# A change to a kernel

A Trainium2 kernel in Tile for eight cores. Each change is traced through the code before it is run; then its result is given, and at the end why.

## The inputs

From the reference program:

~~~python
D_MODEL = 1024
BATCH = 1
SEQ = 512
DEPTH = 2
N_META = 16
D_CONV = D_MODEL
CONV_WIDTH = 31
D_RWKV = D_MODEL
HEAD_SIZE = 64
N_RWKV_HEADS = D_RWKV // HEAD_SIZE
RANK_W = 64
RANK_A = 64
RANK_G = 128
D_FF = 2816
LN_EPS = 1e-5
GN_EPS = 64e-5
ALPHA = (2 * DEPTH) ** 0.25
BETA = (8 * DEPTH) ** -0.25
RWKV_COLS = 3 * D_RWKV + RANK_W + RANK_A + RANK_G
N_IN = 2 * D_CONV + RWKV_COLS + 2 * D_MODEL
kernel_name = "hybrid_conformer_rwkv7_macaron_deepnorm"
_drawn_inputs = setup_float32
def setup_float32(seed: int = 0) -> dict:
    key = jax.random.key(0)
    ks = iter(jax.random.split(key, 40))
    nrm = lambda shape, s: jax.random.normal(next(ks), shape, jnp.float32) * s
    gain = lambda shape: 1.0 + nrm(shape, 0.02)
    D, F, Ld = D_MODEL, D_FF, DEPTH
    return {
        "x": nrm((BATCH, SEQ, D), 1.0),
        "meta_tokens": nrm((N_META, D), 1.0),
        "ln1_g": gain((Ld, D)), "ln1_b": nrm((Ld, D), 0.02),
        "ffn1_wg": nrm((Ld, D, F), D ** -0.5),
        "ffn1_wu": nrm((Ld, D, F), D ** -0.5),
        "ffn1_wd": nrm((Ld, F, D), F ** -0.5 * BETA),
        "w_in": nrm((Ld, D, N_IN), D ** -0.5),
        "time_mix": jax.random.uniform(next(ks), (Ld, RWKV_COLS), jnp.float32),
        "conv_w": nrm((Ld, CONV_WIDTH, D_CONV), CONV_WIDTH ** -0.5),
        "conv_b": nrm((Ld, D_CONV), 0.02),
        "conv_ln_g": gain((Ld, D_CONV)), "conv_ln_b": nrm((Ld, D_CONV), 0.02),
        "conv_wo": nrm((Ld, D_CONV, D), D_CONV ** -0.5),
        "w0": jax.random.uniform(next(ks), (Ld, D_RWKV), jnp.float32, -6.0, 1.0),
        "w_up": nrm((Ld, RANK_W, D_RWKV), 0.5 * RANK_W ** -0.5),
        "a0": nrm((Ld, D_RWKV), 0.1),
        "a_up": nrm((Ld, RANK_A, D_RWKV), RANK_A ** -0.5),
        "g_up": nrm((Ld, RANK_G, D_RWKV), RANK_G ** -0.5),
        "k_k": 0.85 + nrm((Ld, D_RWKV), 0.02),
        "k_a": gain((Ld, D_RWKV)),
        "r_k": nrm((Ld, N_RWKV_HEADS, HEAD_SIZE), 0.1),
        "lnx_g": gain((Ld, D_RWKV)), "lnx_b": nrm((Ld, D_RWKV), 0.02),
        "rwkv_wo": nrm((Ld, D_RWKV, D), D_RWKV ** -0.5),
        "w_out": nrm((Ld, D, D), D ** -0.5 * BETA),
        "ln2_g": gain((Ld, D)), "ln2_b": nrm((Ld, D), 0.02),
        "ffn2_wg": nrm((Ld, D, F), D ** -0.5),
        "ffn2_wu": nrm((Ld, D, F), D ** -0.5),
        "ffn2_wd": nrm((Ld, F, D), F ** -0.5 * BETA),
        "ln3_g": gain((Ld, D)), "ln3_b": nrm((Ld, D), 0.02),
    }
def setup_float32(seed=0):
    import zlib
    import numpy as np
    out = dict(_drawn_inputs(seed))
    spreads = {}
    factors = {'conv_b': 8.0,
     'conv_ln_g': 8.0,
     'conv_ln_b': 8.0,
     'w_up': 8.0,
     'a0': 8.0,
     'k_k': 8.0,
     'k_a': 8.0,
     'lnx_g': 8.0,
     'lnx_b': 8.0}
    for name, (base, spread) in spreads.items():
        noise = np.random.default_rng([zlib.crc32(name.encode()), seed]).standard_normal(out[name].shape)
        drawn = base * np.exp(spread * noise) if base else spread * noise
        out[name] = __import__('jax').numpy.asarray(drawn.astype(out[name].dtype))
    for name, factor in factors.items():
        out[name] = (out[name] * factor).astype(out[name].dtype)
    return out
def setup_inputs():
    return {k: jnp.asarray(v).astype(jnp.bfloat16) for k, v in setup_float32(0).items()}
~~~

## The kernel

This version passes the check below. Parts that the changes do not touch are left out, as marked.

~~~python
import math
import ml_dtypes
import numpy as np
import concourse.bass as bass
from concourse import mybir
AF = mybir.ActivationFunctionType
ALU = mybir.AluOpType
BF = mybir.dt.bfloat16
F32 = mybir.dt.float32
I32 = mybir.dt.int32
G8 = [list(range(8))]
AX = ("core_a", "core_b", "hbm")
P = 128
D = 1024
KT = 8
FS = 352
NTOK = 528
META = 16
C = 88
PIECES = [(0, 264), (264, 264)]
ALPHA = 4.0 ** 0.25
# ... lines 22 to 28 stand in the diff
    s = {}
    for f in ("ffn1", "ffn2"):
# ... lines 31 to 39 left out
def _consts():
    cols = []
    off = {}
    def add(name, a):
        b = np.zeros((P, a.shape[1]), np.float32)
        b[: a.shape[0]] = a
        off[name] = (sum(x.shape[1] for x in cols), a.shape[1])
        cols.append(b)
    eye = np.eye(P)
    bd = np.kron(np.eye(2), np.ones((64, 64)))
    add("ident", eye)
    add("ones", np.full((P, P), 1.0 / D))
# ... lines 52 to 65 left out
    r = np.ones((P, max(t for _, t in PIECES)))
# ... lines 67 to 69 left out
def kernel(tc, ins, outs):
    nc = tc.nc
    V, S, T_, GP, SY = nc.vector, nc.scalar, nc.tensor, nc.gpsimd, nc.sync
# ... lines 73 to 75 left out
    from contextlib import ExitStack
    with ExitStack() as es:
        cp = es.enter_context(tc.sbuf_pool(name="cst", bufs=1))
# ... lines 79 to 81 left out
        def sb(shape, dt, tag, bufs=2):
            return sp.tile(shape, dt, name=tag, tag=tag, bufs=NBUF.get(tag, bufs))
        def big(rows, cols):
            return sp.tile([P, 2112], BF, name="big", tag="big", bufs=4)[:rows, :cols]
# ... lines 86 to 105 stand in the diff
        def K(name, rows=P):
            o, w = coff[name]
            return cst[:rows, o : o + w]
        def dma(out, in_, eng=None, after=None):
            i = (eng or SY).dma_start(out=out, in_=in_)
            if after is not None:
                tc.add_manual_dep(
                    i.ins, after.name,
                    mybir.DependencyInfo(mybir.DependencyClass.Sync, mybir.DependencyReason.DATA),
# ... lines 115 to 121 stand in the diff
                dma(cst[:], cdram[:, :])
        def later(key, out, in_):
            pend.append((key, lambda after: dma(out, in_, after=after)))
        def load_ffn(l, f):
            key = "ffn%d%s" % (l, f)
            alt = (l, f) == (1, "ffn1")
            gu = wp.tile([P, 2, KT, FS], BF, name="gu", tag="o_conv_wo" if alt else "gu", bufs=1)
            wg, wu = gu[:, 0], gu[:, 1]
            wd = wp.tile([P, 3, D], BF, name="wd", tag="o_rwkv_wo" if alt else "wd", bufs=1)
            for hf in range(2):
                for w, nm in ((wg, "_wg"), (wu, "_wu")):
                    k0 = 4 * hf
                    later(key, w[:, k0 : k0 + 4], ins[f + nm][l, k0 * P : (k0 + 4) * P].rearrange("(k p) f -> p k f", p=P))
            later(key, wd[:, 0:2, :], ins[f + "_wd"][l, 0:256].rearrange("(k p) f -> p k f", p=P))
            later(key, wd[:96, 2, :], ins[f + "_wd"][l, 256:352])
            ffnw[l, 0 if f == "ffn1" else 1] = (wg, wu, wd, key)
        SEC = [3072, 2048, 4096, 0, 1024, 5376, 6400]
        def load_mix(l):
            key = "mix%d" % l
            wi = wp.tile([P, 7, KT, P], BF, name="wi", tag="wi", bufs=1)
            wl = wp.tile([P, KT, 256], BF, name="wl", tag="wl", bufs=1)
            wup = wp.tile([P, P], BF, name="wup", tag="wup", bufs=1)
            gup = wp.tile([P, P], BF, name="gup", tag="gup", bufs=1)
            later(key, wl[:], ins["w_in"][l, :, 5120:5376].rearrange("(k p) f -> p k f", p=P))
            later(key, wup[0:64, :], ins["w_up"][l])
            later(key, wup[64:128, :], ins["a_up"][l])
            later(key, gup[:], ins["g_up"][l])
            for s, o in enumerate(SEC):
                later(key, wi[:, s], ins["w_in"][l, :, bass.ds(spid * P + o, P)].rearrange("(k p) f -> p k f", p=P))
            mixw[l] = (wi, wl, wup, gup, key)
        def load_out(l):
            key = "out%d" % l
            r = []
            for nm in ("conv_wo", "rwkv_wo", "w_out"):
                w = wp.tile([P, KT, D], BF, name="o_" + nm, tag="o_" + nm, bufs=1)
                v = ins[nm][l].rearrange("(k p) f -> p k f", p=P)
                for q in range(4):
                    later(key, w[:, 2 * q : 2 * q + 2, :], v[:, 2 * q : 2 * q + 2, :])
                r.append(w)
            outw[l] = (*r, key)
# ... lines 162 to 164 left out
        load_ffn(0, "ffn1")
        flush("ffn0ffn1")
        V.memset(vrB[:], 0.0)
        for j, nm in enumerate(("ln1_g", "ln1_b", "ln2_g", "ln2_b", "ln3_g", "ln3_b", "conv_ln_g", "conv_ln_b")):
            dma(vrA[16 * j : 16 * j + 16, :], ins[nm][:, :].rearrange("l (a b) -> (l a) b", b=P), GP)
        for j, nm in enumerate(("w0", "a0", "k_k", "k_a", "r_k", "lnx_g", "lnx_b", "conv_b")):
            src = ins[nm][:, :, :].rearrange("l h n -> l (h n)") if nm == "r_k" else ins[nm][:, :]
            dma(vrB[2 * j : 2 * j + 2, :], src, GP)
        for l in range(2):
            v = ins["time_mix"][l, 0:3072].rearrange("(s d) -> s d", d=D)
            dma(vrB[16 + 3 * l : 19 + 3 * l, :], v[:, bass.ds(gpid * P, P)], GP)
        dma(vrB[22:26, :], ins["time_mix"][:, 3072:3328].rearrange("l (a b) -> l a b", b=P), GP)
        dma(vrC[:], ins["conv_w"][:, :, :].rearrange("l t c -> (l t) c"), GP)
        load_mix(0)
        flush("mix0")
        h0T = wp.tile([P, KT, NTOK], BF, name="h0T", tag="o_rwkv_wo", bufs=1)
        def tr_in(src, rows, col):
            pt = ps(BF)
            for k in range(KT):
                T_.transpose(pt[:, k * P : k * P + rows], src[:rows, k * P : (k + 1) * P], K("ident")[:rows, :rows])
            v = pt[:].rearrange("p (k t) -> p k t", k=KT)[:, :, :rows]
            return v, h0T[:, :, col : col + rows]
        v, o = tr_in(xme, META, 0)
        V.tensor_copy(o, v)
        for j in range(4):
            v, o = tr_in(xin[:, j, :], P, META + j * P)
            if j % 2 == 0:
                V.tensor_copy(o, v)
            else:
                S.copy(o, v)
        vA = cp.tile([P, P], F32, name="vA")
        vB = cp.tile([P, 32], F32, name="vB")
        vC = cp.tile([P, 2, 4, 8], BF, name="vC")
        vD = cp.tile([P, 32], F32, name="vD")
        wcv = [cp.tile([P, 32, 32], BF, name="wcv%d" % l) for l in range(2)]
        def vecA(v, l):
            return vA[:, v * 16 + l * 8 : v * 16 + l * 8 + 8]
        NB = {n: j for j, n in enumerate(("w0", "a0", "k_k", "k_a", "r_k", "lnx_g", "lnx_b", "conv_b"))}
# ... lines 203 to 205 left out
        def vectors():
            pt = ps(BF)
            T_.transpose(pt[:, 0:P], vrA[:], K("ident"))
            V.tensor_copy(vA[:], pt[:, 0:P])
            pt = ps(BF)
            T_.transpose(pt[:, 0:32], vrB[:], K("ident")[:32, :32])
            V.tensor_copy(vB[:], pt[:, 0:32])
            V.tensor_scalar(vD[:, 0:4], vB[:, 0:4], scalar1=0.5, scalar2=None, op0=ALU.mult)
            V.tensor_scalar(vD[:, 4:6], vB[:, 6:8], scalar1=0.5, scalar2=None, op0=ALU.mult)
            V.tensor_scalar(vD[:, 6:8], vB[:, 6:8], scalar1=-0.5, scalar2=1.0, op0=ALU.mult, op1=ALU.add)
            V.tensor_scalar(vD[:, 16:26], vB[:, 16:26], scalar1=-1.0, scalar2=1.0, op0=ALU.mult, op1=ALU.add)
            pt = ps(BF)
            T_.transpose(pt[:, 0:62], vrC[:], K("ident")[:62, :62])
            cw = cp.tile([P, 2, 32], BF, name="cw")
            V.memset(cw[:], 0.0)
            V.tensor_scalar(cw[:, :, 0:31], pt[:, 0:62].rearrange("p (l t) -> p l t", l=2), scalar1=0.5, scalar2=None, op0=ALU.mult)
            for j in range(4):
                for g in range(4):
                    GP.tensor_copy(
                        vC[32 * j : 32 * j + 32, :, g, :],
                        cw[32 * g : 32 * g + 32, :, :].rearrange("p l (q j) -> p l q j", j=4)[:, :, :, j],
                    )
            for l in range(2):
                GP.tensor_tensor(
                    wcv[l][:],
                    K("eye4").unsqueeze(1).broadcast_to([P, 32, 32]),
                    vC[:, l].rearrange("p g q -> p (g q)").unsqueeze(2).broadcast_to([P, 32, 32]),
                    op=ALU.mult,
                )
        def rn(ap, n):
            return ap.rearrange("p (r n) -> p r n", n=n)
        def exchange(pi, out, in_, **kw):
            with tc.collective(replica_groups=G8, shared_outs=[out], sems=1, stream="p%d" % pi) as cc:
# ... lines 239 to 244 stand in the diff
            y = sb([P, N], F32, tag + "y", 3)[:rows]
            V.tensor_scalar(y.bitcast(I32), x.bitcast(I32), scalar1=-0.5, scalar2=1597463007.0, op0=ALU.mult, op1=ALU.add)
# ... lines 247 to 252 left out
        hs = [None] * len(PIECES)
        def norm(x, xb, n, l, gi, bi, out):
            mp = ps()
            for k in range(KT):
                T_.matmul(mp[:, :n], lhsT=K("ones"), rhs=xb[:, k, :], start=k == 0, stop=k == KT - 1)
            xc = sb([P, KT, n], F32, "xc")
# ... lines 259 to 271 stand in the diff
            wg, wu, wd, key = ffnw[l, f]
            flush(key)
            ff = []
            for m, (c0, M) in enumerate(MT):
# ... lines 276 to 281 stand in the diff
                S.activation(th[:M], g[:M, :T], AF.Tanh, scale=0.5)
                V.scalar_tensor_tensor(th[:M], th[:M], 1.0, g[:M, :T], op0=ALU.add, op1=ALU.mult)
# ... lines 284 to 290 stand in the diff
                for m, (c0, M) in enumerate(MT):
                    T_.matmul(y[:, :T], lhsT=wd[:M, m, o * P : (o + 1) * P], rhs=ff[m][:M], start=m == 0, stop=m == 2)
                if o % 2 == 0:
# ... lines 294 to 301 stand in the diff
            n = T // 8
# ... lines 303 to 309 stand in the diff
            x = sb([P, KT, n], F32, "lx")
            smv = sm[:, :T].rearrange("p (k n) -> p k n", n=n)
            V.scalar_tensor_tensor(x[:], smv, scale, hs[pi][:], op0=ALU.mult, op1=ALU.add)
            xb = sb([P, KT, n], BF, "b")
# ... lines 314 to 320 stand in the diff
            GP.tensor_scalar(h[:], hb[:, 0:KT, :], scalar1=ALPHA, scalar2=0.0, op0=ALU.mult, op1=ALU.add)
            hs[pi] = h
            if lowrank:
                wl = mixw[l][1]
                lp = ps()
                for i in range(2):
                    for k in range(KT):
# ... lines 328 to 334 stand in the diff
        state = {}
        def mix_in(pi, l, hT):
            t0, T = PIECES[pi]
            n = T // 8
            nch = T // C
            wi, wl, wup, gup, key = mixw[l]
            flush(key)
            def proj(s):
                z = ps()
                for k in range(KT):
                    T_.matmul(z[:, :T], lhsT=wi[:, s, k, :], rhs=hT[:, :, k, :], start=k == 0, stop=k == KT - 1)
                return z
            def tmix(key, src, col, dt, out=None):
                zt = zprev.pop((l, key), None)
                if zt is None:
                    zt = sb([P, 1 + T], BF, "zt%s" % key, 2)
# ... lines 351 to 353 left out
                if len(src.shape) == 3:
                    S.activation(rn(zt[:, 1:], n), src, AF.Identity, scale=tm)
                else:
                    S.activation(zt[:, 1:], src, AF.Identity, scale=tm)
                if pi + 1 < len(PIECES):
                    zn = sb([P, 1 + PIECES[pi + 1][1]], BF, "zt%s" % key, 2)
                    S.copy(zn[:, 0:1], zt[:, T : T + 1])
                    zprev[l, key] = zn
                o = sb([P, T], dt, "f" if dt == F32 else "b")
                if len(src.shape) == 3:
                    V.scalar_tensor_tensor(rn(o[:], n), src, ot, rn(zt[:, 0:T], n), op0=ALU.mult, op1=ALU.add)
# ... lines 365 to 367 left out
            za = tmix("lw", hT[:, :, KT, :], 22 + 2 * l, BF)
            zg = tmix("lg", hT[:, :, KT + 1, :], 23 + 2 * l, BF)
# ... lines 370 to 381 stand in the diff
            cs = sb([P, T], F32, "f")
            V.tensor_tensor_scan(cs[:], K("rst")[:, :T], ld[:], 0.0, op0=ALU.mult, op1=ALU.add)
# ... lines 384 to 386 left out
            S.activation(ec[:, :, 1:], cs3, AF.Exp)
            ei = sb([P, nch, C], F32, "f")
            S.activation(ei[:], cs3, AF.Exp, scale=-1.0)
            ta = sb([P, T], F32, "f")
# ... lines 391 to 412 stand in the diff
            inv = sb([C, nch, 2], F32, "inv")
            V.tensor_scalar(inv[:], n2[:C, : 2 * nch].rearrange("p (c h) -> p c h", h=2), scalar1=1e-24, scalar2=None, op0=ALU.max)
            V.reciprocal(inv[:], inv[:])
            minv = sb([C, 2, nch, C], BF, "minv", 2)
            for h in range(2):
                V.tensor_tensor(
                    minv[:, h],
                    K("msu", C).unsqueeze(1).broadcast_to([C, nch, C]),
                    inv[:, :, h].unsqueeze(2).broadcast_to([C, nch, C]),
                    op=ALU.mult,
# ... lines 423 to 428 stand in the diff
            V.scalar_tensor_tensor(at[:], c3(kh), -1.0, ec[:, :, 0:C], op0=ALU.mult, op1=ALU.mult)
# ... lines 430 to 435 stand in the diff
            V.tensor_tensor(rt[:], c3(rm), ec[:, :, 1:], op=ALU.mult)
            ecC = ec[:, :, C : C + 1].broadcast_to([P, nch, C])
            bh = sb([P, nch, C], BF, "b")
# ... lines 439 to 450 stand in the diff
            for c in range(nch):
                pt = ps(BF)
                for q, srct in enumerate((at[:, c, :], vm[:, c * C : (c + 1) * C], bh[:, c, :], kh2[:, c, :])):
# ... lines 454 to 459 stand in the diff
                for h in range(2):
                    a = ps()
                    hp = slice(64 * h, 64 * h + 64)
# ... lines 463 to 489 stand in the diff
                        else:
                            a = ps()
                            for c in range(nch):
                                cc_ = slice(c * C, (c + 1) * C)
# ... lines 494 to 514 stand in the diff
                for h in range(2):
                    T_.matmul(a[:C, h * 128 : (h + 1) * 128], lhsT=ttT[:, h, c, :], rhs=rhs_t[:, c, h, :], start=True, stop=True)
                V.tensor_tensor(
                    wu_[:, c].rearrange("p w h d -> p h w d"),
# ... lines 519 to 524 stand in the diff
            Uc = lambda c: wu_[:, c, 1].rearrange("p h d -> p (h d)")
# ... lines 526 to 530 left out
            bdb = K("bdm").unsqueeze(1).broadcast_to([P, nch, P])
            mt = sb([P, nch, P], BF, "mt", 2)
# ... lines 533 to 538 stand in the diff
                for h in range(2):
# ... lines 540 to 543 left out
            rpt = sb([P, nch, C], BF, "b")
# ... lines 545 to 550 stand in the diff
                st = sb([P, P], BF, "st", 5)
                V.memset(st[:], 0.0)
            for c in range(nch):
# ... lines 554 to 557 left out
                V.scalar_tensor_tensor(tcn[:], st[:], ec[:, c, C : C + 1], qs[:, c, :], op0=ALU.mult, op1=ALU.add)
# ... lines 559 to 579 stand in the diff
            V.tensor_tensor(ycs[:], rb[:, :T], ycs[:], op=ALU.mult)
            V.tensor_scalar(ycs[:], ycs[:], scalar1=vecB("lnx_g", l), scalar2=vecB("lnx_b", l), op0=ALU.mult, op1=ALU.add)
            V.tensor_tensor(ycs[:], ycs[:], bv[:], op=ALU.add)
# ... lines 583 to 589 stand in the diff
            n = T // 8
            wi = mixw[l][0]
            def proj(s):
                z = ps()
                for k in range(KT):
                    T_.matmul(z[:, :T], lhsT=wi[:, s, k, :], rhs=hT[:, :, k, :], start=k == 0, stop=k == KT - 1)
# ... lines 596 to 601 stand in the diff
                ub = sb([P, T + 32], BF, "ub")
                V.memset(ub[:], 0.0)
            th = sb([P, T], F32, "f")
            S.activation(th[:], zb[:, :T], AF.Tanh, scale=0.5)
            V.scalar_tensor_tensor(ub[:, 30 : 30 + T], th[:], 1.0, za[:, :T], op0=ALU.add, op1=ALU.mult)
            if pi + 1 < len(PIECES):
                un = sb([P, PIECES[pi + 1][1] + 32], BF, "ub")
# ... lines 609 to 629 stand in the diff
            for o in range(KT):
# ... lines 631 to 633 left out
        def mix_own(pi, l, rc):
            t0, T = PIECES[pi]
            n = T // 8
            flush(outw[l][3])
# ... lines 638 to 648 stand in the diff
            return h1
        def mix_out(pi, l, rc, yr, h1):
            t0, T = PIECES[pi]
            n = T // 8
            _, rwo, wout, _ = outw[l]
            y2 = outproj(rwo, yr, n)
            h2 = sb([P, KT, n], F32, "f")
# ... lines 656 to 716 stand in the diff
~~~

## The check

Each version is built for the chip and then run in the instruction-level simulator with its race detector on. The run must end, and the outputs must be finite and agree with the reference within bounds. A version can fail by a data race, a semaphore race, a deadlock, NaN or inf, wrong values, a read of memory that it has not written, or a refusal by the build. The simulator fills memory that was never written with NaN and refuses most reads of bytes that still belong to an earlier tile. Tile gives a tile its slot at its first write; tiles of one tag take their slots in the order in which the code first writes them, while other ready work may be reordered; a deadlock over slots is found when the kernel is built. The race detector takes semaphore waits and drains, with what follows from them, as order. Queue order serves between TensorE's matmuls and transposes, except in the row-tile case below; on another engine it does not order a compute instruction's write after an earlier compute instruction's read, whatever the distance. It also counts as data races, when nothing orders them, two engines on one PSUM bank and 32-partition quadrant, reads included; two matmuls from different row tiles of one tiling mode into one bank and quadrant; and two Pool instructions in which different Q7 cores both read or both write the same 16 partitions, the cores being counted from each operand's start partition. A wait on an engine's compute instruction covers its earlier compute instructions. Most reads of SBUF or PSUM bytes last written under another tensor's name are refused, padding included.

## Change 1, to the kernel above

~~~diff
--- before.py
+++ after.py
@@ -22,7 +22,8 @@
 LN_EPS = 1e-5
 GN_EPS = 64e-5
 MT = [(0, 128), (128, 128), (256, 96)]
-NBUF = {"f": 19, "b": 26}
+NBUF = {"f": 18, "b": 25}
+PUMP_US = 2.0
 LEVELS = [1, 2, 4, 8, 16, 32, 64]
 LDK = -0.5 * math.exp(-0.5)
 def input_shard_spec():
@@ -86,20 +87,90 @@
         def ps(dt=F32):
             return pp.tile([P, 512 if dt == F32 else 1024], dt, name="ps", tag="ps", bufs=8)
         pend = []
+        def last_pe():
+            pe = [i for i in nc.all_instructions() if "Mat" in type(i).__name__]
+            return pe[-1] if pe else None
         def pump(k=1):
             for _ in range(k):
                 if pend:
-                    pe = [i for i in nc.all_instructions() if "Mat" in type(i).__name__]
-                    pend.pop(0)[1](pe[-1] if pe else None)
+                    pend.pop(0)[1](last_pe())
         def flush(key):
             while any(q[0] == key for q in pend):
                 pump()
+        class Interleave:
+            def __init__(self):
+                self.th = []
+                self.ev = {}
+                self.eng = {}
+                self.seen = 0
+                self.next_pump = 0.0
+            def add(self, gen, ready=0.0):
+                self.th.append([ready, len(self.th), gen, None])
+            def cost(self):
+                ins_ = list(nc.all_instructions())
+                new, self.seen = ins_[self.seen :], len(ins_)
+                c = {}
+                for i in new:
+                    e = i.engine
+                    if not len(i.outs) or "DMA" in type(i).__name__:
+                        continue
+                    try:
+                        n = math.prod(q[1] for q in list(i.outs[0].ap)[1:])
+                    except Exception:
+                        continue
+                    if e == mybir.EngineType.PE:
+                        t = max(0.028, n * 0.00052)
+                    elif e == mybir.EngineType.DVE:
+                        t = 0.07 + n * 0.00104
+                    elif e == mybir.EngineType.Activation:
+                        t = 0.1 + n * 0.0008
+                    else:
+                        t = 0.1 + n * 0.002
+                    c[e] = c.get(e, 0) + t
+                return c
+            def run(self):
+                E = mybir.EngineType
+                self.cost()
+                while self.th:
+                    live = [t for t in self.th if t[3] is None or t[3] in self.ev]
+                    for t in live:
+                        if t[3] is not None:
+                            t[0] = max(t[0], self.ev[t[3]])
+                            t[3] = None
+                    t = min(live, key=lambda t: (t[0], t[1]))
+                    self.now = t
+                    try:
+                        y = next(t[2])
+                    except StopIteration:
+                        y = None
+                        self.th.remove(t)
+                    c = self.cost()
+                    e = t[0]
+                    if E.PE in c:
+                        e = max(e, self.eng.get(E.PE, 0)) + c.pop(E.PE)
+                        self.eng[E.PE] = e
+                    end = e
+                    for g, w in c.items():
+                        x = max(e, self.eng.get(g, 0)) + w
+                        self.eng[g] = x
+                        end = max(end, x)
+                    t[0] = end + 0.25
+                    if isinstance(y, tuple):
+                        t[3] = y
+                    elif y is not None:
+                        t[0] += y
+                    while pend and self.next_pump < e:
+                        pump()
+                        self.next_pump = max(self.next_pump + PUMP_US, e - 3 * PUMP_US)
+            def post(self, key):
+                self.ev[key] = self.now[0]
+        IL = Interleave()
         spid = SY.partition_id()
         gpid = GP.partition_id()
         vpid = V.partition_id()
         cst = cp.tile([P, NCST], BF, name="cst")
         xin = wp.tile([P, 4, D], BF, name="xin", tag="o_w_out", bufs=1)
-        xme = cp.tile([META, D], BF, name="xme")
+        xme = big(META, D)
         vrA = cp.tile([P, P], BF, name="vrA")
         vrB = cp.tile([32, P], BF, name="vrB")
         vrC = cp.tile([62, P], BF, name="vrC")
@@ -115,7 +186,7 @@
                     reason="throttle",
                 )
             return i
-        dma(xme[:], ins["meta_tokens"][:, :])
+        dma(xme, ins["meta_tokens"][:, :])
         for j in range(4):
             dma(xin[:, j, :], ins["x"][0, j * P : (j + 1) * P, :])
             if j == 0:
@@ -239,6 +310,7 @@
                 (r,) = cc.sems
                 inc = cc.remote_dma_broadcast_einops(out, in_, remote_sem=r, **kw)
                 cc.wait_inc(r, inc, acquire=[out])
+            yield 2.2
         def rsqrt(v, rows, N, eps, tag):
             x = sb([P, N], F32, tag + "x")[:rows]
             V.tensor_scalar(x, v, scalar1=eps, scalar2=None, op0=ALU.add)
@@ -259,13 +331,16 @@
             V.tensor_tensor(xc[:], x, mp[:, :n].unsqueeze(1).broadcast_to([P, KT, n]), op=ALU.subtract)
             sq = sb([P, KT, n], BF, "b")
             S.activation(sq[:], xc[:], AF.Square)
+            yield
             vp = ps()
             for k in range(KT):
                 T_.matmul(vp[:, :n], lhsT=K("ones"), rhs=sq[:, k, :], start=k == 0, stop=k == KT - 1)
             rs = rsqrt(vp[:, :n], P, n, LN_EPS, "ln")
+            yield 1.0
             V.tensor_tensor(xc[:], xc[:], rs.unsqueeze(1).broadcast_to([P, KT, n]), op=ALU.mult)
             V.tensor_tensor(xc[:], xc[:], vecA(gi, l).unsqueeze(2).broadcast_to([P, KT, n]), op=ALU.mult)
             V.tensor_tensor(out, xc[:], vecA(bi, l).unsqueeze(2).broadcast_to([P, KT, n]), op=ALU.add)
+            yield 0.3
         def ffn(pi, l, f, rhs):
             t0, T = PIECES[pi]
             n = T // 8
@@ -276,6 +351,7 @@
                 g, u = ps(), ps()
                 for k in range(KT):
                     T_.matmul(g[:M, :T], lhsT=wg[:, k, c0 : c0 + M], rhs=rhs(k), start=k == 0, stop=k == KT - 1)
+                yield -0.25
                 for k in range(KT):
                     T_.matmul(u[:M, :T], lhsT=wu[:, k, c0 : c0 + M], rhs=rhs(k), start=k == 0, stop=k == KT - 1)
                 th = sb([P, T], F32, "fth", 2)
@@ -284,7 +360,7 @@
                 fm = sb([P, T], BF, "ff%d" % m)
                 V.tensor_tensor(fm[:M], th[:M], u[:M, :T], op=ALU.mult)
                 ff.append(fm)
-                pump()
+                yield
             snd = big(P, 8 * KT * n).rearrange("p (r k n) -> p r k n", r=8, k=KT)
             for o in range(KT):
                 y = ps()
@@ -294,8 +370,9 @@
                     S.copy(snd[:, :, o, :], rn(y[:, :T], n))
                 else:
                     V.tensor_copy(snd[:, :, o, :], rn(y[:, :T], n))
+                yield -0.6
             rcv = big(P, 8 * KT * n).rearrange("p (r f) -> p r f", r=8)
-            exchange(pi, rcv, snd.rearrange("p r k n -> p r (k n)"), rearrange="R p S f -> S p R f")
+            yield from exchange(pi, rcv, snd.rearrange("p r k n -> p r (k n)"), rearrange="R p S f -> S p R f")
             return rcv
         def ffn_norm(pi, l, f, rcv, gi, bi, lowrank=False, final=False):
             t0, T = PIECES[pi]
@@ -303,7 +380,7 @@
             sm = ps()
             for r in range(8):
                 T_.matmul(sm[:, :T], lhsT=K("ident"), rhs=rcv[:, r, :], start=r == 0, stop=r == 7)
-            return resid_norm(pi, l, sm, 0.25, gi, bi, lowrank, final)
+            return (yield from resid_norm(pi, l, sm, 0.25, gi, bi, lowrank, final))
         def resid_norm(pi, l, sm, scale, gi, bi, lowrank=False, final=False):
             t0, T = PIECES[pi]
             n = T // 8
@@ -314,7 +391,8 @@
             S.copy(xb[:], x[:])
             W = KT + 2 if lowrank else KT
             hb = sb([P, W, n], BF, "hb")
-            norm(x[:], xb, n, l, gi, bi, hb[:, 0:KT, :])
+            yield
+            yield from norm(x[:], xb, n, l, gi, bi, hb[:, 0:KT, :])
             if final:
                 return hb
             h = sb([P, KT, n], F32, "hs", 3)
@@ -328,7 +406,7 @@
                         T_.matmul(lp[:, i * n : (i + 1) * n], lhsT=wl[:, k, i * P : (i + 1) * P], rhs=hb[:, k, :], start=k == 0, stop=k == KT - 1)
                 S.copy(hb[:, KT:, :], lp[:, : 2 * n].rearrange("p (k n) -> p k n", n=n))
             hT = sb([P, 8, W, n], BF, "hT")
-            exchange(pi, hT[:].rearrange("p r k n -> p r (k n)"), hb[:].rearrange("p k n -> p (k n)"), repeat="R p f -> S p R f")
+            yield from exchange(pi, hT[:].rearrange("p r k n -> p r (k n)"), hb[:].rearrange("p k n -> p (k n)"), repeat="R p f -> S p R f")
             return hT
         zprev = {}
         uprev = {}
@@ -370,12 +448,14 @@
             S.activation(za[0:64], za[0:64], AF.Tanh)
             S.activation(zg[:], zg[:], AF.Tanh, scale=0.5)
             V.tensor_scalar(zg[:], zg[:], scalar1=1.0, scalar2=None, op0=ALU.add)
+            yield
             xw = ps()
             T_.matmul(xw[:, :T], lhsT=wup[0:64, :], rhs=za[0:64, :], start=True, stop=True)
             xa = ps()
             T_.matmul(xa[:, :T], lhsT=wup[64:128, :], rhs=za[64:128, :], start=True, stop=True)
             gt = ps()
             T_.matmul(gt[:, :T], lhsT=gup[:], rhs=zg[:], start=True, stop=True)
+            yield
             ld = sb([P, T], F32, "f")
             S.activation(ld[:], xw[:, :T], AF.Tanh, scale=0.5, bias=vD[:, 0 + l : 1 + l])
             V.tensor_scalar(ld[:], ld[:], scalar1=LDK, scalar2=LDK, op0=ALU.mult, op1=ALU.add)
@@ -391,22 +471,24 @@
             S.activation(ta[:], xa[:, :T], AF.Tanh, scale=0.5, bias=vD[:, 2 + l : 3 + l])
             gs = sb([P, T], BF, "b")
             S.activation(gs[:], gt[:, :T], AF.Copy, scale=0.5)
-            pump()
+            yield
             zk = proj(0)
-            pump()
             km = tmix("k", zk[:, :T], 16 + 3 * l + 1, F32)
+            yield -0.5
             zr = proj(1)
-            pump()
             rm = tmix("r", zr[:, :T], 16 + 3 * l + 0, F32)
+            yield -0.5
             zv = proj(2)
-            pump()
             vm = tmix("v", zv[:, :T], 16 + 3 * l + 2, BF)
+            IL.post(("z", pi, l))
+            yield
             def c3(t):
                 return t[:].rearrange("p (c t) -> p c t", t=C)
             kh = sb([P, T], F32, "f")
             V.tensor_scalar(kh[:], km[:], scalar1=vecB("k_k", l), scalar2=None, op0=ALU.mult)
             sqk = sb([P, T], BF, "b")
             S.activation(sqk[:], kh[:], AF.Square)
+            yield
             n2 = ps()
             for c in range(nch):
                 T_.matmul(n2[:C, 2 * c : 2 * c + 2], lhsT=sqk[:, c * C : (c + 1) * C], rhs=K("hind"), start=True, stop=True)
@@ -423,6 +505,7 @@
                 )
             ab = sb([P, T], F32, "f")
             V.scalar_tensor_tensor(ab[:], ta[:], 1.0, kh[:], op0=ALU.add, op1=ALU.mult)
+            yield
             bt = sb([P, nch, C], BF, "b")
             V.scalar_tensor_tensor(bt[:], c3(ab), 0.5, ei[:], op0=ALU.mult, op1=ALU.mult)
             at = sb([P, nch, C], BF, "b")
@@ -430,6 +513,7 @@
             k2 = sb([P, T], F32, "f")
             V.tensor_scalar(k2[:], ta[:], scalar1=vD[:, 4 + l : 5 + l], scalar2=vD[:, 6 + l : 7 + l], op0=ALU.mult, op1=ALU.add)
             V.tensor_tensor(k2[:], k2[:], km[:], op=ALU.mult)
+            yield
             kt = sb([P, nch, C], BF, "b")
             V.tensor_tensor(kt[:], c3(k2), ei[:], op=ALU.mult)
             rt = sb([P, nch, C], BF, "b")
@@ -439,12 +523,14 @@
             V.tensor_tensor(bh[:], bt[:], ecC, op=ALU.mult)
             kh2 = sb([P, nch, C], BF, "b")
             V.tensor_tensor(kh2[:], kt[:], ecC, op=ALU.mult)
+            yield
             bo = sb([P, T], BF, "b")
             V.scalar_tensor_tensor(bo[:], rm[:], vecB("r_k", l), k2[:], op0=ALU.mult, op1=ALU.mult)
             bp = ps()
             T_.matmul(bp[:, :T], lhsT=K("bdm"), rhs=bo[:], start=True, stop=True)
             bv = sb([P, T], F32, "f")
             V.tensor_tensor(bv[:], bp[:, :T], vm[:], op=ALU.mult)
+            yield -0.3
             bg = big(C, nch * 640)
             rhs_t = bg[:, : nch * 256].rearrange("p (c h d) -> p c h d", h=2, d=128)
             tok = bg[:, nch * 256 :].rearrange("p (c q d) -> p c q d", q=3, d=P)
@@ -454,6 +540,7 @@
                     T_.transpose(pt[:C, q * P : (q + 1) * P], srct, K("ident"))
                 S.copy(tok[:, c], pt[:C, P : 4 * P].rearrange("p (q d) -> p q d", d=P))
                 V.tensor_copy(rhs_t[:, c, :, 0:64], pt[:C, 0:P].rearrange("p (h d) -> p h d", d=64))
+            yield -0.8
             prods = big(C, 4 * 2 * T).rearrange("p (x h c t) -> p x h c t", x=4, h=2, t=C)
             def prod(lhs, rhs, mask, x):
                 o = prods[:, x]
@@ -463,27 +550,31 @@
                     for c in range(nch):
                         T_.matmul(a[:C, c * C : (c + 1) * C], lhsT=lhs[hp, c, :], rhs=rhs[hp, c, :], start=True, stop=True)
                     V.tensor_tensor(o[:, h], a[:C, :T].rearrange("p (c t) -> p c t", t=C), mask(h), op=ALU.mult)
-                pump()
                 return o
             def bmask(nm):
                 return lambda h: K(nm, C).unsqueeze(1).broadcast_to([C, nch, C])
             nt = prod(bt, at, lambda h: minv[:, h], 0)
+            yield -0.8
             akt = prod(kt, at, bmask("msu"), 1)
+            yield -0.8
             art = prod(bt, rt, bmask("miu"), 2)
+            yield -0.8
             arkt = prod(kt, rt, bmask("miu"), 3)
+            yield
             I = K("ident", C)[:, :C]
             Ib = I.unsqueeze(1).broadcast_to([C, nch, C])
             tt = ttT = None
             for b in LEVELS:
                 last = b == LEVELS[-1]
-                z = sb([C, 2, nch, C], BF, "tz")
+                z = sb([C, 2, nch, C], BF, "tz", 3)
                 for h in range(2):
                     a = ps()
                     for c in range(nch):
                         T_.matmul(a[:C, c * C : (c + 1) * C], lhsT=nt[:, h, c, :], rhs=I if tt is None else tt[:, h, c, :], start=True, stop=True)
                     V.tensor_tensor(z[:, h], a[:C, :T].rearrange("p (c t) -> p c t", t=C), bmask("m%d" % b)(h), op=ALU.mult)
+                yield
                 if not last:
-                    t2 = sb([C, 2, nch, C], BF, "tt")
+                    t2 = sb([C, 2, nch, C], BF, "tt", 4)
                     for h in range(2):
                         if tt is None:
                             GP.tensor_tensor(t2[:, h], z[:, h], Ib, op=ALU.add)
@@ -494,21 +585,22 @@
                                 T_.matmul(a[:C, cc_], lhsT=I, rhs=tt[:, h, c, :], start=True, stop=False)
                                 T_.matmul(a[:C, cc_], lhsT=ttT[:, h, c, :], rhs=z[:, h, c, :], start=False, stop=True)
                             S.copy(t2[:, h], a[:C, :T].rearrange("p (c t) -> p c t", t=C))
-                t2T = sb([C, 2, nch, C], BF, "ttT")
+                t2T = sb([C, 2, nch, C], BF, "ttT", 4)
                 for h in range(2):
                     a = ps()
                     for c in range(nch):
                         T_.matmul(a[:C, c * C : (c + 1) * C], lhsT=z[:, h, c, :], rhs=I if ttT is None else ttT[:, h, c, :], start=True, stop=True)
                     V.tensor_tensor(t2T[:, h], a[:C, :T].rearrange("p (c t) -> p c t", t=C), Ib if ttT is None else ttT[:, h], op=ALU.add)
-                pump()
                 if not last:
                     tt = t2
                 ttT = t2T
+                yield
             a = ps()
             for c in range(nch):
                 for h in range(2):
                     T_.matmul(a[:C, (2 * c + h) * 64 : (2 * c + h + 1) * 64], lhsT=akt[:, h, c, :], rhs=tok[:, c, 0, 64 * h : 64 * h + 64], start=True, stop=True)
             S.copy(rhs_t[:, :, :, 64:128], a[:C, : nch * 128].rearrange("p (c h d) -> p c h d", h=2, d=64))
+            yield
             wu_ = sb([C, nch, 2, 2, 64], BF, "wu_", 2)
             for c in range(nch):
                 a = ps()
@@ -519,6 +611,7 @@
                     a[:C, 0:256].rearrange("p (h w d) -> p h w d", h=2, w=2),
                     inv[:, c, :].unsqueeze(2).unsqueeze(3).broadcast_to([C, 2, 2, 64]), op=ALU.mult,
                 )
+            yield
             mq = ps()
             qq = ps()
             Wc = lambda c: wu_[:, c, 0].rearrange("p h d -> p (h d)")
@@ -533,6 +626,7 @@
             V.tensor_tensor(mt[:], mq[:, : nch * P].rearrange("p (c d) -> p c d", d=P), bdb, op=ALU.mult)
             qs = sb([P, nch, P], F32, "qs", 2)
             V.tensor_tensor(qs[:], qq[:, : nch * P].rearrange("p (c d) -> p c d", d=P), bdb, op=ALU.mult)
+            yield -0.8
             rp = ps()
             y0 = ps()
             for c in range(nch):
@@ -545,6 +639,9 @@
             V.tensor_tensor(rpt[:], rp[:, :T].rearrange("p (c t) -> p c t", t=C), rt[:], op=ALU.add)
             y0s = sb([P, T], F32, "f")
             S.copy(y0s[:], y0[:, :T])
+            yield
+            if pi > 0:
+                yield ("state", pi - 1, l)
             yp = ps()
             st = state.get(l)
             if st is None:
@@ -559,21 +656,27 @@
                 s2 = sb([P, P], BF, "st", 5)
                 V.tensor_tensor(s2[:], mp[:, :P], tcn[:], op=ALU.add)
                 st = s2
+                yield
             state[l] = st
+            IL.post(("state", pi, l))
             yb = sb([P, T], BF, "b")
             V.tensor_tensor(yb[:], yp[:, :T], y0s[:], op=ALU.add)
+            yield
             yc = ps()
             T_.matmul(yc[:, :T], lhsT=K("cmat"), rhs=yb[:], start=True, stop=True)
             sqy = sb([P, T], BF, "b")
             S.activation(sqy[:], yc[:, :T], AF.Square)
             ycs = sb([P, T], F32, "f")
             S.copy(ycs[:], yc[:, :T])
+            yield
             vy = ps()
             for c in range(nch):
                 T_.matmul(vy[:C, 2 * c : 2 * c + 2], lhsT=sqy[:, c * C : (c + 1) * C], rhs=K("hind64"), start=True, stop=True)
             rs = rsqrt(vy[:C, : 2 * nch], C, 2 * nch, GN_EPS, "gn")
+            yield 1.0
             rse = sb([C, 2 * nch, 64], BF, "rse")
             V.tensor_copy(rse[:], rs.unsqueeze(2).broadcast_to([C, 2 * nch, 64]))
+            yield
             rb = ps(BF)
             for c in range(nch):
                 T_.transpose(rb[:, c * C : (c + 1) * C], rse[:, 2 * c : 2 * c + 2, :].rearrange("p h d -> p (h d)"), K("ident", C)[:, :C])
@@ -583,7 +686,7 @@
             ysn = sb([P, T], BF, "b")
             V.tensor_tensor(ysn[:], ycs[:], gs[:], op=ALU.mult)
             yr = sb([P, 8, n], BF, "yrcv")
-            exchange(pi, yr[:], rn(ysn[:], n), rearrange="R p S f -> S p R f")
+            yield from exchange(pi, yr[:], rn(ysn[:], n), rearrange="R p S f -> S p R f")
             return yr
         def mix_conv(pi, l, hT):
             t0, T = PIECES[pi]
@@ -596,6 +699,7 @@
                 return z
             snd = sb([P, 8, 3, n], BF, "cs_snd", 2)
             za = proj(3)
+            yield -0.25
             zb = proj(4)
             ub = uprev.pop(l, None)
             if ub is None:
@@ -609,21 +713,24 @@
                 V.memset(un[:, 30:], 0.0)
                 V.tensor_copy(un[:, 0:30], ub[:, T : T + 30])
                 uprev[l] = un
+                IL.post(("u", pi, l))
             ug = sb([P, 4, T + 28], BF, "ug", 1)
             for g in range(4):
                 for j in range(4):
                     o_, i_ = ug[32 * j : 32 * j + 32, g, :], ub[32 * g : 32 * g + 32, j : j + T + 28]
                     (S.copy if (g * 4 + j) % 3 == 2 else GP.tensor_copy)(o_, i_)
+            yield
             cv = ps()
             for q in range(8):
                 for g in range(4):
                     T_.matmul(cv[32 * g : 32 * g + 32, :T], lhsT=wcv[l][:, g * 8 + q, :], rhs=ug[:, g, 4 * q : 4 * q + T], start=q == 0, stop=q == 7)
             S.activation(snd[:, :, 0, :], rn(cv[:, :T], n), AF.Identity, bias=vecB("conv_b", l))
             for j in range(2):
+                yield
                 z = proj(5 + j)
                 S.activation(snd[:, :, 1 + j, :], rn(z[:, :T], n), AF.Tanh, scale=0.5)
             rc = sb([P, 8, 3, n], BF, "cs_rcv")
-            exchange(pi, rc[:].rearrange("p r k n -> p r (k n)"), snd[:].rearrange("p r k n -> p r (k n)"), rearrange="R p S f -> S p R f")
+            yield from exchange(pi, rc[:].rearrange("p r k n -> p r (k n)"), snd[:].rearrange("p r k n -> p r (k n)"), rearrange="R p S f -> S p R f")
             return rc
         def outproj(w, rhs, n):
             y = ps()
@@ -638,11 +745,12 @@
             cwo = outw[l][0]
             pre = sb([P, KT, n], F32, "f")
             u = rc[:, :, 0, :]
-            norm(u, u, n, l, 6, 7, pre[:])
+            yield from norm(u, u, n, l, 6, 7, pre[:])
             th = sb([P, KT, n], F32, "f")
             S.activation(th[:], pre[:], AF.Tanh, scale=0.5)
             us = sb([P, KT, n], BF, "b")
             V.scalar_tensor_tensor(us[:], th[:], 1.0, pre[:], op0=ALU.add, op1=ALU.mult)
+            yield
             yc = outproj(cwo, us, n)
             h1 = sb([P, KT, n], F32, "f")
             V.scalar_tensor_tensor(h1[:], rc[:, :, 1, :], 1.0, yc[:, :T].rearrange("p (k n) -> p k n", n=n), op0=ALU.add, op1=ALU.mult)
@@ -656,61 +764,66 @@
             V.scalar_tensor_tensor(h2[:], rc[:, :, 2, :], 1.0, y2[:, :T].rearrange("p (k n) -> p k n", n=n), op0=ALU.add, op1=ALU.mult)
             hm = sb([P, KT, n], BF, "b")
             V.scalar_tensor_tensor(hm[:], h1[:], 0.5, h2[:], op0=ALU.mult, op1=ALU.add)
+            yield
             m = outproj(wout, hm, n)
-            return resid_norm(pi, l, m, 0.5, 2, 3)
+            return (yield from resid_norm(pi, l, m, 0.5, 2, 3))
         np_ = len(PIECES)
-        hT = [None] * np_
-        first = [None]
         for pi, (t0, T) in enumerate(PIECES):
             n = T // 8
             h = sb([P, KT, n], F32, "hs", 3)
             V.tensor_scalar(h[:], h0T[:, :, bass.ds(vpid * n + t0, n)], scalar1=ALPHA, scalar2=None, op0=ALU.mult)
             hs[pi] = h
-        R = range(np_)
-        for l in range(2):
-            rcv = [None] * np_
-            for pi in R:
-                t0, T = PIECES[pi]
+        def conv_thread(pi, l, hT, box):
+            if pi > 0:
+                yield ("u", pi - 1, l)
+            rc = yield from mix_conv(pi, l, hT)
+            h1 = yield from mix_own(pi, l, rc)
+            box.append((rc, h1))
+            IL.post(("conv", pi, l))
+        def main(pi):
+            t0, T = PIECES[pi]
+            n = T // 8
+            lead = pi == 0
+            hT = None
+            for l in range(2):
                 if l == 0:
-                    rhs = lambda k, t0=t0, T=T: h0T[:, k, t0 : t0 + T]
+                    rhs = lambda k: h0T[:, k, t0 : t0 + T]
                 else:
-                    rhs = lambda k, h=hT[pi]: h[:, :, k, :]
-                rcv[pi] = ffn(pi, l, 0, rhs)
-            if l == 0:
-                vectors()
-            load_out(l)
-            hx = [None] * np_
-            for pi in R:
-                hx[pi] = ffn_norm(pi, l, 0, rcv[pi], 0, 1, lowrank=True)
-            load_ffn(l, "ffn2")
-            yr = [None] * np_
-            rc = [None] * np_
-            h1 = [None] * np_
-            for pi in R:
-                yr[pi] = mix_in(pi, l, hx[pi])
-                rc[pi] = mix_conv(pi, l, hx[pi])
-                h1[pi] = mix_own(pi, l, rc[pi])
-            if l == 0:
-                load_ffn(1, "ffn1")
-                load_mix(1)
-            for pi in R:
-                hT[pi] = mix_out(pi, l, rc[pi], yr[pi], h1[pi])
-            for pi in R:
-                rcv[pi] = ffn(pi, l, 1, lambda k, h=hT[pi]: h[:, :, k, :])
-            for pi in R:
-                hT[pi] = ffn_norm(pi, l, 1, rcv[pi], 4, 5, final=l == 1)
-        for pi, (t0, T) in enumerate(PIECES):
-            n = T // 8
+                    rhs = lambda k, h=hT: h[:, :, k, :]
+                rcv = yield from ffn(pi, l, 0, rhs)
+                if lead:
+                    if l == 0:
+                        vectors()
+                    load_out(l)
+                    load_ffn(l, "ffn2")
+                hx = yield from ffn_norm(pi, l, 0, rcv, 0, 1, lowrank=True)
+                box = []
+                IL.add(conv_thread(pi, l, hx, box), IL.now[0] + 1.0)
+                if pi > 0:
+                    yield ("z", pi - 1, l)
+                yr = yield from mix_in(pi, l, hx)
+                yield ("conv", pi, l)
+                rc, h1 = box[0]
+                if lead and l == 0:
+                    load_ffn(1, "ffn1")
+                    load_mix(1)
+                hT = yield from mix_out(pi, l, rc, yr, h1)
+                rcv = yield from ffn(pi, l, 1, lambda k, h=hT: h[:, :, k, :])
+                hT = yield from ffn_norm(pi, l, 1, rcv, 4, 5, final=l == 1)
             pt = ps(BF)
             for k in range(KT):
-                T_.transpose(pt[:n, k * P : (k + 1) * P], hT[pi][:, k, :], K("ident"))
+                T_.transpose(pt[:n, k * P : (k + 1) * P], hT[:, k, :], K("ident"))
             to = big(n, D)
             S.copy(to, pt[:n, :])
             al = wp.tile([n, 8, D], BF, name="al%d" % pi, tag="o_conv_wo" if pi % 2 else "o_rwkv_wo", bufs=1)
-            exchange(pi, al[:], to, repeat="R p f -> S p R f")
+            yield from exchange(pi, al[:], to, repeat="R p f -> S p R f")
             o = outs[0][0]
             if t0 == 0:
                 dma(o[0 : n - META, :], al[META:n, 0, :])
                 dma(o[n - META : T - META, :].rearrange("(r p) d -> p r d", p=n), al[:, 1:8, :])
             else:
                 dma(o[t0 - META : t0 - META + T, :].rearrange("(r p) d -> p r d", p=n), al[:, :, :])
+        for pi in range(np_):
+            IL.add(main(pi))
+        with tc.manual_schedule(engines={mybir.EngineType.PE, mybir.EngineType.DVE, mybir.EngineType.Activation, mybir.EngineType.SP}):
+            IL.run()
~~~

### Trace

1. The hunks, in order.
 - Constants: `NBUF` goes to 18 for `f` and 25 for `b`; `PUMP_US` is new.
 - `Interleave` traces generator threads, choosing the least modelled time; `last_pe` is split out.
 - `xme` moves from pool `cst` to tag `big`.
 - `exchange`, `norm`, `ffn`, `ffn_norm`, `resid_norm`, `mix_in`, `mix_conv`, `mix_own`, `mix_out` become generators with yields; `pump()` calls move into `run`.
 - `tz` gets 3 buffers, `tt` and `ttT` 4.
 - Events `z`, `state`, `u`, `conv` are posted and awaited.
 - The driver becomes `main(0)`, `main(1)` and one `conv_thread` per piece and layer, under `manual_schedule` for PE, DVE, Activation and SP. Pool is not in that set.

2. `xme = big(META, D)`: does any reader touch bytes outside the write? The DMA writes rows 0 to 15, columns 0 to 1023; `tr_in` reads `src[:16, k*128:(k+1)*128]` for k = 0..7, ending at column 1024. The same name writes and reads. Closed.

3. Carried values. Piece 1 enters `mix_in` after `("z", 0, l)`, posted after all five `tmix` calls of piece 0, so each `zprev.pop` finds its tile. Piece 1 reads `state.get(l)` after `("state", 0, l)`, which follows `state[l] = st`. Piece 1's convolution pops `uprev[l]` after `("u", 0, l)`, which follows `uprev[l] = un`. `box[0]` is read after `("conv", pi, l)`, posted after `box.append`. Values are right in each case.

4. Tag `big`, four slots. A piece holds `snd` and `rcv`, or `bg` and `prods`, or `to`: at most two. Two pieces hold four. `xme` ends with the opening transposes. Closed.

5. Tag `xc`, two slots, now live across two yields. Could three norms be open? `conv_thread` runs `norm` in `mix_own`, but `main(pi)` then is in `mix_in` or waiting on `conv`, so one norm per piece is open. Two slots serve. `hb`, `hT`, `inv`, `minv`, `wu_`, `mt`, `qs` likewise hold one live tile per piece across the yields. `tt` and `ttT` need an old and a new per piece, four in all; `tz` needs two of its three.

6. `f` and `b`. One `mix_in` holds about `ei`, `ta`, `km`, `rm`, `kh`, `ab` at its `f` peak, and about ten `b` tiles; two pieces come to roughly 13 and 20, with the convolution adding a few. Lines are left out, so the sum is not exact; nothing printed exceeds 18 or 25.

7. PSUM, eight slots. Values held across yields are `xw`, `xa`, `gt`; `g`; `za`; `yp`. Typical sums stay within eight when the traced order lets readers proceed.

8. Tag `ug`: `ug = sb([P, 4, T + 28], BF, "ug", 1)`, and `NBUF` names only `f` and `b`, so there is one slot. The diff places a bare `yield` between the sixteen copies that write it and the `cv` matmuls that read it. Can piece 1 write its `ug` in that gap? `IL.post(("u", 0, l))` stands before the copies in the same segment, so the only gate opens first.

9. The clock of that gap. `post` stores `self.now[0]`, the segment's starting time; call it s. Of the 16 copies, g*4+j = 2, 5, 8, 11, 14 go to ScalarE and 11 to Pool. Each writes 264 + 28 = 292 elements per partition, so a Pool copy is charged 0.1 + 292 × 0.002 = 0.684, and eleven cost 7.5. The zb projection adds 8 × 264 × 0.00052 = 1.1. Thread conv0 therefore returns near s + 8.9 at the earliest.

10. Is conv1 waiting by then? The two mains alternate in `ffn` about one 1.1 segment apart. In layer 0 `vectors()` charges main0 about 6 more, mostly Pool work, delaying main0 rather than main1. So conv1 is added near, or before, conv0's second segment. Once `u` is posted, its time is max(own, s). It traces `za` (1.1), yields -0.25, then `zb`, `ub` and its own `ug` copies. This starts roughly 1 to 3 after s, well before s + 8.9. The traced order is therefore ug0 writes, ug1 writes, cv0 reads of ug0.

11. Does that order stop the machine? The first write of ug1 must wait for ug0's slot, released only by the cv0 matmuls on TensorE. The ScalarE copies into ug1 wait likewise, and under `manual_schedule` ScalarE keeps the traced order, so all ScalarE work traced later stands behind them. cv0 stays behind all TensorE work traced before it.

12. Between about s + 2 and s + 8.9, main0 continues `mix_in`. Its segments include `S.activation(sqk[:], kh[:], AF.Square)`, a `yield`, then `n2` matmuls with `lhsT=sqk`. Before them, `zk`, `zr` and `zv` are each read by ScalarE in `tmix`. If the `sqk` activation follows the ug1 copies and `n2` precedes cv0, the cycle is: ug1 copy waits for cv0, cv0 stands behind `n2`, `n2` waits for `sqk`, `sqk` stands behind the ug1 copy. Nearly seven units hold several main0 segments. After `z` is posted main1 adds such pairs too, its `za` Tanh on ScalarE feeding `xw`. Blocked `tmix` reads also keep PSUM slots occupied. TensorE too is in the `manual_schedule` set and keeps the traced order, so cv0 cannot overtake `n2`.

13. Could Pool's freedom undo this? Pool may reorder, but its ug1 copies need the same slot, and the five ScalarE copies remain in place. It does not.

14. Other tags: `ub` has two slots for ub0 and un; layer 1 reuses them long after. `zt` behaves the same way. `st` has five slots for a chain holding two at a time. `exchange` keeps its own stream per piece, in the same traced order on all cores.

15. Weighing. Values, first writes and operand placement close. The single `ug` slot does not: piece 1's write is traced ahead of piece 0's last read, with ScalarE-fed TensorE work between. This depends on the modelled times, which are estimated, but the margin is several units. The forecast is a slot deadlock found when the kernel is built.

Verdict before the run: it deadlocks (chance of passing: 32 in 100).

### Result

The version passed the check.

## Why change 1 passed

A near version deadlocked:

~~~text
concourse.bass_interp.DeadlockException: Deadlock detected!
Tile ttT_1603 (needed by I-1608, InstTensorTensor from kernel.py::593) is waiting for a slot of tag 'ttT' (without tag= or offset=, a tile's tag is its name) of pool 'act' (bufs=2); all of that tag's slots are held by ttT_1539, ttT_1553.
Tile ps_1665 (needed by I-1666, InstMatmult from kernel.py::585) is waiting for a slot of tag 'ps' (without tag= or offset=, a tile's tag is its name) of pool 'psm' (bufs=8); all of that tag's slots are held by ps_1604, ps_1609, ps_1632, ps_1637, ps_1643, ps_1648, ps_1654, ps_1659.
[cut]
~~~

From that version to this one:

~~~diff
--- before.py
+++ after.py
@@ -23,5 +23,5 @@
 GN_EPS = 64e-5
 MT = [(0, 128), (128, 128), (256, 96)]
-NBUF = {"f": 19, "b": 26}
+NBUF = {"f": 18, "b": 25}
 PUMP_US = 2.0
 LEVELS = [1, 2, 4, 8, 16, 32, 64]
@@ -171,5 +171,5 @@
         cst = cp.tile([P, NCST], BF, name="cst")
         xin = wp.tile([P, 4, D], BF, name="xin", tag="o_w_out", bufs=1)
-        xme = cp.tile([META, D], BF, name="xme")
+        xme = big(META, D)
         vrA = cp.tile([P, P], BF, name="vrA")
         vrB = cp.tile([32, P], BF, name="vrB")
@@ -187,5 +187,5 @@
                 )
             return i
-        dma(xme[:], ins["meta_tokens"][:, :])
+        dma(xme, ins["meta_tokens"][:, :])
         for j in range(4):
             dma(xin[:, j, :], ins["x"][0, j * P : (j + 1) * P, :])
@@ -567,5 +567,5 @@
             for b in LEVELS:
                 last = b == LEVELS[-1]
-                z = sb([C, 2, nch, C], BF, "tz")
+                z = sb([C, 2, nch, C], BF, "tz", 3)
                 for h in range(2):
                     a = ps()
@@ -575,5 +575,5 @@
                 yield
                 if not last:
-                    t2 = sb([C, 2, nch, C], BF, "tt")
+                    t2 = sb([C, 2, nch, C], BF, "tt", 4)
                     for h in range(2):
                         if tt is None:
@@ -586,5 +586,5 @@
                                 T_.matmul(a[:C, cc_], lhsT=ttT[:, h, c, :], rhs=z[:, h, c, :], start=False, stop=True)
                             S.copy(t2[:, h], a[:C, :T].rearrange("p (c t) -> p c t", t=C))
-                t2T = sb([C, 2, nch, C], BF, "ttT")
+                t2T = sb([C, 2, nch, C], BF, "ttT", 4)
                 for h in range(2):
                     a = ps()
~~~

The easiest place to break was the solve loop `for b in LEVELS:`. Each pass writes a new `t2T` with `V.tensor_tensor(t2T[:, h], ..., Ib if ttT is None else ttT[:, h], op=ALU.add)`, so after the first level the instruction that fills the new tile reads the old one. The old slot cannot be freed before the new tile has a slot. One piece therefore needs two slots at that point.

In the kernel before the change `mix_in` was traced to its end for one piece before the next, so the default of two was enough. Here the `yield`s inside the loop let two pieces be in it together, each holding a current `ttT`. Four slots, `"ttT", 4`, cover an old and a new tile for both.

The near version has two. Its message says `ttT_1603`, needed by an `InstTensorTensor`, waits while `ttT_1539` and `ttT_1553` hold all slots, likely one per piece. The eight held `ps` tiles are likely a consequence, since the stalled addition stops PSUM from being read out. `tt` also gets four, though it has no such self-wait: `S.copy` fills its new tile from PSUM, and the matmuls with `rhs=tt[:, h, c, :]` that read the old one need no new `tt` slot. `tz` gets three. No run shown has either alone at two.

The deciding rule is a slot given at first write, which comes from the check's text, and kept until the last reader; the message shows only that the slots are held.

On a chip. No chip run of this version is shown, and a pass in the simulator leaves that open.

The trace in hindsight. Step 5 counted `ttT` correctly; for `tt` it counted more than the code needs, since the new tile's filling instruction does not read the old one. The forecast failed at steps 12 and 15. Step 12 rests on "If the `sqk` activation follows the ug1 copies and `n2` precedes cv0". Neither half was shown by stepping `run`, yet step 15 treated the cycle as likely. The pass shows that no such cycle closed; which link fails is not shown by any run.

Step 10 does not show that `vectors()` delays main0 "rather than main1". In `run`, `x = max(e, self.eng.get(g, 0)) + w` gives Pool one shared clock, so main1's `GP.tensor_scalar(h[:], ...)` is charged behind that work if main1 reaches it before that clock. Neither thread was stepped to see, so the statement is open, not shown false.

One slot for `ug` is not a self-wait like the near version's. Its writers read `ub`, and its slot is freed by the `cv` matmuls, which need no new `ug`. A deadlock there needs a particular order across threads, which had to be listed instruction by instruction.

To carry over. When a change interleaves loops that each fill a new tile with an instruction that reads the old one, count an old and a new slot for every loop in flight. Treat a deadlock that needs a cross-thread order as open until that order is listed.
